# A change to a kernel

A Trainium2 kernel in Tile. Each change is traced through the code before it is run; then its result is given, and at the end why.

## The inputs

From the reference program:

~~~python
D_MODEL = 1024
BATCH = 1
SEQ = 256
DEPTH = 4
GRID_W = 64
CTX_LEN = 256
N_MIXERS = 3
N_A = (DEPTH + 2) // 3
N_B = (DEPTH + 1) // 3
N_C = DEPTH // 3
ALPHA = (2.0 * DEPTH) ** 0.25
BETA_INIT = (8.0 * DEPTH) ** -0.25
D_FF = 4 * D_MODEL
EPS = 1e-6
LN_EPS = 1e-5
H_A = 8
DK_A = D_MODEL // H_A
DV_A = D_MODEL // H_A
KEY_A = H_A * DK_A
VAL_A = H_A * DV_A
CONV_CH_A = 2 * KEY_A + VAL_A
IN_A = CONV_CH_A + VAL_A + 4 * H_A
CONV_K = 5
CHUNK_A = 64
H_B = 8
DH_B = D_MODEL // (2 * H_B)
DV_B = 2 * DH_B
QK_B = 2 * H_B * DH_B
IN_B = 2 * QK_B + H_B * DV_B
Q_BLOCK = 128
ROPE_BASE = 10000.0
H_C = 4
DQK_C = D_MODEL // (2 * H_C)
DV_C = D_MODEL // H_C
QK_C = H_C * DQK_C
VAL_C = H_C * DV_C
IN_C = 2 * QK_C + 2 * VAL_C + 4 * H_C
CHUNK_C = 64
kernel_name = 'hybrid_gdn_diffattn_mlstm_deepnorm_dit'
~~~

The reference program's inputs, by name, type and shape:

~~~text
x: float32 [1, 256, 1024]
c: float32 [1, 1024]
ctx: float32 [1, 256, 1024]
c_ctx: float32 [1024]
w_mod: float32 [4, 1024, 6144]
b_mod: float32 [4, 6144]
ln_g: float32 [4, 2, 1024]
ln_b: float32 [4, 2, 1024]
w_in_a: float32 [2, 1024, 4128]
conv_a: float32 [2, 5, 3072]
a_log_a: float32 [2, 2, 8]
dt_bias_a: float32 [2, 2, 8]
norm_a: float32 [2, 128]
w_out_a: float32 [2, 1024, 1024]
w_in_b: float32 [1, 1024, 3072]
lam_b: float32 [1, 4, 64]
subln_b: float32 [1, 128]
w_out_b: float32 [1, 1024, 1024]
w_in_c: float32 [1, 1024, 3088]
gate_bias_c: float32 [1, 4, 4]
norm_c: float32 [1, 1024]
w_out_c: float32 [1, 1024, 1024]
w1: float32 [4, 1024, 4096]
w2: float32 [4, 4096, 1024]
~~~

## The kernel

This version passes the check below. Parts that the changes do not touch are left out, as marked.

~~~python
import math
from contextlib import ExitStack
import numpy as np
import concourse.bass as bass
import concourse.tile as tile
from concourse import mybir
from concourse._compat import with_exitstack
F32 = mybir.dt.float32
F32R = mybir.dt.float32r
I32 = mybir.dt.int32
AF = mybir.ActivationFunctionType
ALU = mybir.AluOpType
AX = mybir.AxisListType
P = 128
D = 1024
NT = 512
NS = 256
DEPTH = 4
ALPHA = (2.0 * DEPTH) ** 0.25
EPS = 1e-6
LN_EPS = 1e-5
LAM_INIT = 0.8 - 0.6 * math.exp(-0.3)
NEG = -1.0e30
LO, HI = slice(0, NT), slice(NT, 2 * NT)
CTX = slice(0, NS)
LAT = slice(NS, NT)
STREAM = (CTX, LAT)
BOTH = (0, 1)
WPRI = 300
NU, NV = 32, 8
WRAW, WHL, WM = 3, 2, 4
KEEP = 4
NFIRST, NSTART = 4, 5
STARTTAGS = "dddoo"
SSTEP = 1
START_ORDER = "W0 W1 W2 M0 C0 m1 U00 n1 W3 U10 C1 U20 U30 W4 U01 m2 n2 U11 C2 U21 U31 U40 U41 m3 n3 U02 C3 U12 U22 U32 U42 U03 U13 U23 U33 U43"
MODTAG = "oos"
AHEAD = 1
MODS = ((0, 2, 3, 4, 7, 8, 10, 12, 13, 14, 16, 20, 22, 23, 24, 25, 26, 27, 28), (8, 11, 12, 14, 16, 20, 21, 22, 24, 28))
LAG = 1
UPLAG = 1, 0
TV = 4, 4, 4
VT = "dddo"
AM = 0, 1, 1, 1, 1, 1, 0, 0, 1, 1, 1, 0
MM = 1, 0, 2, 2, 2, 1, 0
PREP = 6
AW, KW = "wm", "raw"
CPRI = 200
VPRI = 200
QPRI = 200
SY = (2, 2)
QKIN = 0, 0
QKW = (6, 0)
GJ = 31
XY = 0, 0, 0, 0
APRI = 200
STAGS = "sds"
RPRI = 100
NORM = 0, 1, 12, 0, 12, 20, 18
VADD = 1, 2, 3
HACT = 1,
RACT = 1,
TAGS = "dddo"
TURNS = ((0, 4), (0, 4)), ((4, 8), (0, 1)), ((4, 8), (1, 2)), ((4, 8), (2, 4))
PACE = (((1, 1, 1, 1, 1, 1, 2), (2,)), ((1, 1, 3, 0, 1, 1, 2), (2,)))
QW = 1
JOBS = ('K03 K10 K11 K12 K13 Z00 Q00 Q01 Q02 Z01 Q03 Q10 Q11 Q12 Z02 Z03 Z10 V00 Z11 Q13 Z12 Z13 V10 V01 V02 V03 V11 V12 V13', 'K03 K10 Z00 K11 Q00 Q01 Q10 Z01 Z10 Z11 K12 K13 Q11 V00 Z02 Z03 Q02 V01 Z12 V02 V03 Q12 V10 Q03 Z13 V11 V12 V13 Q13')
ORDER = ((0, 1, 2, 3), (1, 0, 3, 2))
OFF = {}
_n = 0
for _name, _w in (("b_mod", 4 * 48), ("ln_g", 64), ("ln_b", 64), ("conv", 240), ("norm_a", 2), ("a_log", 32),
                  ("dt_bias", 32), ("subln", 1), ("lam", 256), ("gate_bias", 16), ("norm_c", 8), ("c", 16)):
    OFF[_name] = _n
    _n += _w
NPAR = _n
COFF = {}
_n = 0
for _name in ("ident", "tri_f", "tri_b", "neg_f", "neg_b", "ones"):
    COFF[_name] = _n
    _n += 128
NCONST = _n
QUAD = [(2 * d + b // 2, b % 2, d, b) for d in range(2) for b in range(4)]
def s32(n, s=32):
    return slice(s * n, s * n + s)
def c128(c):
    return slice(128 * c, 128 * c + 128)
def chain_of(*gens):
    for g in gens:
        yield from g
def span(streams):
    return slice(0, NT) if len(streams) == 2 else STREAM[streams[0]]
class Net:
    def __init__(self, ctx, tc, ins, out, layers, dbg):
        self.tc, self.nc, self.ins, self.out, self.dbg = tc, tc.nc, ins, out, dbg
        self.layers = layers
        mk = lambda name, bufs, **k: ctx.enter_context(tc.tile_pool(name=name, bufs=bufs, **k))
        self.const = mk("const", 1)
        self.small = mk("small", 2)
        self.wp = mk("wp", 3)
        self.up = mk("up", NU)
        self.dram = mk("dram", 2, space=bass.MemoryType.DRAM)
        self.psp = mk("psp", 1, space=bass.MemoryType.PSUM)
    def u(self, name, cols=1024):
        if cols <= NT:
            return self.up.tile([P, cols], F32, tag="v", name=name, bufs=NV)
        return self.up.tile([P, cols], F32, tag="u", name=name)
    def ps(self, name="psd", tag="d"):
        return self.psp.tile([P, NT], F32, tag=tag, name=name, bufs={"d": 3, "s": 3, "o": 2}[tag])
    def sm(self, name, n, bufs=2):
        return self.small.tile([P, n], F32, tag=name, name=name, bufs=bufs)
    def cst(self, name):
        return self.cons[:, COFF[name]:COFF[name] + 128]
    def par(self, name, i, n=1):
        return self.pars[:, OFF[name] + i:OFF[name] + i + n]
    def load(self, out, src):
        with self.tc.issue_after(self.asked) if self.asked is not None else ExitStack():
            return self.nc.sync.dma_start(out=out, in_=src).ins
    def wblock(self, src, keep=False, queue="sync", tag="raw"):
        nc = self.nc
        with self.tc.high_priority(offset=WPRI):
            raw = self.wp.tile([P, 1024], F32, tag=tag, name="raw", bufs={"raw": WRAW, "wm": WM}[tag])
            if queue == "sync":
                self.load(raw, src)
            else:
                getattr(nc, queue).dma_start(out=raw, in_=src)
            if keep:
                hi, lo = (self.u(n)[:, :].bitcast(F32R) for n in ("khi", "klo"))
            else:
                hi, lo = (self.wp.tile([P, 1024], F32R, tag=n, name=n, bufs=WHL)[:, :] for n in ("whi", "wlo"))
            nc.scalar.copy(hi, raw)
            nc.vector.tensor_tensor(out=lo, in0=raw, in1=hi.bitcast(F32), op=ALU.subtract)
        return hi, lo
    def dense(self, w, act, ps, streams=BOTH):
        nc = self.nc
        hi, lo = w
        c = span(streams)
        for k in range(8):
            rh, rl = act[k]
            s = c128(k)
            nc.tensor.matmul(ps[:, c], hi[:, s], rh[:, c], start=k == 0, stop=False)
            nc.tensor.matmul(ps[:, c], hi[:, s], rl[:, c], start=False, stop=False)
            nc.tensor.matmul(ps[:, c], lo[:, s], rh[:, c], start=False, stop=k == 7)
    def proj(self, src, act, streams=BOTH, w=None):
        ps = self.ps()
        self.dense(w or self.wblock(src), act, ps, streams)
        self.tick()
        return ps
    def heads(self, kind, j):
        w = self.ins["w_in_a"][j] if kind == 0 else self.ins[("", "w_qk_b", "w_qkog_c")[kind]]
        return [w[b] for b in ((8, 9, 10, 32, 11, 0), (0, 8, 1, 9, 2, 10), (0, 4, 1, 16, 5, 2))[kind]]
    def prepare_first(self, srcs, early=WHL):
        self.ahead = [self.wblock(s, keep=i >= early, tag=AW) for i, s in enumerate(srcs)]
    def proj_first(self, srcs, act, streams=BOTH):
        if self.start:
            return self.proj_start(srcs[:NSTART], act)
        ws = self.ahead
        pss = [self.ps(tag=t) for t in TAGS]
        def run(c, turns):
            for ks, bs in turns:
                for k in range(*ks):
                    for w, ps in list(zip(ws, pss))[slice(*bs)]:
                        yield from self.passes(w, act, ps, k, c)
# ... lines 163 to 174 left out
    def passes(self, w, act, ps, k, c):
        for i, (lhs, rhs) in enumerate(((w[0], act[k][0]), (w[0], act[k][1]), (w[1], act[k][0]))):
            self.nc.tensor.matmul(ps[:, c], lhs[:, c128(k)], rhs[:, c], start=k == 0 and i == 0, stop=k == 7 and i == 2)
            yield
    def proj_start(self, srcs, act):
        li, self.start = self.start[0], None
# ... lines 181 to 183 left out
        def fetch(q):
            ws = []
            for g in range(4):
                w = self.u("wm0") if q else self.wp.tile([P, 1024], F32, tag="wm", name="wm", bufs=WM)
                self.load(w, self.ins["w_mod"][li, q, g])
                ws.append(w)
            x = self.u("x0")
            r = self.load(x.rearrange("p (b t) -> p b t", b=2), self.ins["x"][:, 2 * q:2 * q + 2])
            if q == 3:
                self.asked = r
            parts.append((ws, x))
        def operand(q):
            self.mod_cols(li, mods[q], (q,))
            self.affine(li, None, li, 0, aff, 2 * q, 2)
            for s in BOTH:
                for _ in self.emit_h([parts[q][1].rearrange("p (b t) -> p b t", b=2)[:, :, STREAM[s]]], q, s, aff, act, step=SSTEP):
                    pass
# ... lines 201 to 224 left out
    def split(self, src, hi, lo):
        self.nc.scalar.copy(hi, src)
        self.nc.vector.tensor_tensor(out=lo, in0=src, in1=hi.bitcast(F32), op=ALU.subtract)
    def new_act(self, nm, n=8):
        r = []
        for _ in range(n):
            t = self.u(nm)
            r.append((t[:, HI].bitcast(F32R), t[:, LO].bitcast(F32R)))
        return r
    def new_h(self):
        pairs = [tuple(self.u(n).bitcast(F32R) for n in ("hh", "hl")) for _ in range(4)]
        return [(hi[:, c], lo[:, c]) for hi, lo in pairs for c in (LO, HI)] + pairs
    def setup(self):
        nc = self.nc
        self.cons = self.const.tile([P, NCONST], F32, name="cons")
        self.pars = self.const.tile([P, NPAR], F32, name="pars")
        nc.scalar.dma_start(out=self.pars, in_=self.ins["params"])
        nc.scalar.dma_start(out=self.cons, in_=self.ins["consts"])
        c16 = self.par("c", 0, 16)
        th = self.sm("th", 16, 1)
        nc.scalar.activation(th, c16, AF.Tanh, scale=0.5)
        nc.vector.scalar_tensor_tensor(out=th, in0=th, scalar=1.0, in1=c16, op0=ALU.add, op1=ALU.mult)
        self.sil = self.const.tile([P, 8, 38], F32, name="sil")
# ... lines 248 to 250 left out
        self.sel = self.const.tile([P, 8], F32, name="sel")
        nc.vector.tensor_reduce(out=self.sel, in_=self.cst("ident").rearrange("p (g x) -> p x g", g=4)[:, 0:8], op=ALU.add, axis=AX.X)
        self.onesd = self.const.tile([P, 128], F32, name="onesd")
        nc.vector.memset(self.onesd, 1.0 / D)
        self.bias = {}
        for v in (LN_EPS, EPS):
            self.bias[v] = self.const.tile([P, 1], F32, name=f"bias{len(self.bias)}")
            nc.vector.memset(self.bias[v], v)
        def scaled(name, src, f):
            t = self.const.tile([P, src.shape[1]], F32, name=name)
            nc.vector.tensor_scalar(out=t, in0=src, scalar1=f, scalar2=None, op0=ALU.mult)
            return t
        self.lng = scaled("lng", self.par("ln_g", 0, 64), -0.5)
        self.lnag = scaled("lnag", self.par("ln_g", 0, 64), -0.5 * ALPHA)
        self.lnab = scaled("lnab", self.par("ln_b", 0, 64), ALPHA)
        self.convh = scaled("convh", self.par("conv", 0, 240), 0.5)
        self.normh = scaled("normh", self.par("norm_a", 0, 2), 0.5)
        self.normch = scaled("normch", self.par("norm_c", 0, 8), 0.5)
        self.gsub = scaled("gsub", self.par("subln", 0), 1.0 - LAM_INIT)
        self.mod = {}
        self.hn = 0
        self.start = None
        self.asked = None
        self.lag = []
        self.region = ExitStack()
        self.behind = []
        self.chain = None
    def later(self, n, f, *a):
        self.lag.append([n, f, a])
    def tick(self):
        now = [e for e in self.lag if e[0] <= 1]
        self.lag = [[n - 1, f, a] for n, f, a in self.lag if n > 1]
        for _, f, a in now:
            f(*a)
    def flush(self):
        while self.lag:
            self.tick()
    def mod_chunk(self, li, q, u, n, ws, gs=range(4)):
        nc = self.nc
        if li not in self.mod:
            self.mod[li] = self.sm("mod", 96)
        if u == 0 and gs[0] == 0:
            self.mps = self.ps("modps", self.mod_tag)
        for g in gs:
            for i in range(2):
                r = 32 * (2 * (g % 2) + i)
                nc.tensor.matmul(self.mps[r:r + 32, :], self.sil[:, 2 * g + i, 6 - 2 * u:38 - 2 * u],
                                 ws[g][:, 512 * i:512 * i + 512], start=u == 0 and g < 2, stop=u == n - 1 and g >= 2,
                                 tile_position=(0, r))
        if u == n - 1 and gs[-1] == 3:
            sb = self.u("modsb", NT)
            nc.scalar.copy(sb, self.mps)
            return sb
    def mod_cols(self, li, sb, qs):
        nc = self.nc
        n = 2 * len(qs)
        pt = self.ps("modpt", "s")
        for t in range(4):
            nc.tensor.matmul(pt[:, n * t:n * t + n], sb[:, c128(t)], self.sel[:, 0:n], start=True, stop=True)
        for u, q in enumerate(qs):
            v = 2 if q < 4 else 1
            m = self.mod[li].rearrange("p (s j) -> p s j", s=2)
            bias = self.par("b_mod", li * 48, 48)
            for k in range(v):
                o, w = (8 * k + 2 * q, 2) if v == 2 else (4 * q, 4)
                nc.vector.tensor_tensor(out=m[:, :, o:o + w],
                                        in0=pt[:, 0:4 * n].rearrange("p (t x) -> p x t", t=4)[:, 2 * u:2 * u + 2, w * k:w * k + w],
                                        in1=bias[:, o:o + w].unsqueeze(1).to_broadcast([P, 2, w]), op=ALU.add)
    def mvec(self, li, s, j, b=0, n=8):
        o = 48 * s + 8 * j + b
        return self.mod[li][:, o:o + n]
    def affine(self, li, lnk, nli, j, ab=None, b0=0, n=8):
        nc = self.nc
        a, b = ab or (self.sm("affA", 16), self.sm("affB", 16))
        for s in BOTH:
            ss = slice(8 * s + b0, 8 * s + b0 + n)
            sh, sc = self.mvec(nli, s, j, b0, n), self.mvec(nli, s, j + 1, b0, n)
            if lnk is None:
                nc.vector.tensor_scalar(out=a[:, ss], in0=sc, scalar1=1.0, scalar2=None, op0=ALU.add)
                nc.vector.tensor_copy(b[:, ss], sh)
            else:
                o = (li * 2 + lnk) * 8
                nc.vector.scalar_tensor_tensor(out=a[:, ss], in0=sc, scalar=1.0, in1=self.lng[:, o:o + 8], op0=ALU.add, op1=ALU.mult)
                nc.vector.scalar_tensor_tensor(out=b[:, ss], in0=sc, scalar=1.0, in1=self.par("ln_b", o, 8), op0=ALU.add, op1=ALU.mult)
                nc.vector.tensor_tensor(out=b[:, ss], in0=b[:, ss], in1=sh, op=ALU.add)
        return a, b
    def emit_h(self, xs, p0, s, aff, act, r=None, step=2):
        nc = self.nc
        def low(t, hi, lo):
            for i in range(0, 2, step):
                e = slice(i, i + step)
                self.behind[1:] = [self.dve("tensor_tensor", out=lo[:, e], in0=t[:, e], in1=hi[:, e].bitcast(F32), op=ALU.subtract)]
        todo = None
        for p, x in enumerate(xs, p0):
            x = x.rearrange("p (b t) -> p b t", b=2) if len(x.shape) == 2 else x
            if r is not None:
                for i in range(0, 2, step):
                    self.dve("tensor_tensor", out=x[:, i:i + step], in0=x[:, i:i + step], in1=r.unsqueeze(1).to_broadcast([P, step, NS]), op=ALU.mult)
            hi, lo = (t.rearrange("p (b t) -> p b t", b=2)[:, :, STREAM[s]] for t in act[8 + p])
            t = self.u("hf", NT).rearrange("p (b t) -> p b t", b=2)
            for i in range(2):
                k = 8 * s + 2 * p + i
                A, B = (a[:, k:k + 1] for a in aff)
                self.behind[:1] = [nc.scalar.activation(hi[:, i], x[:, i], AF.Identity, bias=B, scale=A).ins]
                if i in HACT:
                    nc.scalar.activation(t[:, i], x[:, i], AF.Identity, bias=B, scale=A)
# ... lines 357 to 363 left out
    def load_res(self, first, streams):
        nc = self.nc
        self.xa = {}
        for s in streams:
            ts = [self.u("xa") for _ in range(2)]
            for i, t in enumerate(ts):
                src = self.ins["x"] if first else self.spill
                nc.gpsimd.dma_start(out=t.rearrange("p (b t) -> p b t", b=4), in_=src[:, 4 * i:4 * i + 4, STREAM[s]])
                if first:
                    nc.scalar.mul(t, t, ALPHA)
            self.xa[s] = ts
    def xs(self, s, b, n=1):
        return self.xa[s][b // 4][:, NS * (b % 4):NS * (b % 4 + n)]
    def residual(self, ps, li, j, b, s, acc=None):
        nc = self.nc
        x = self.xs(s, b)
        self.dve("scalar_tensor_tensor", out=x, in0=ps[:, STREAM[s]], scalar=self.mvec(li, s, j, b, 1), in1=x, op0=ALU.mult, op1=ALU.add)
        if acc is not None and 0 < b < 7:
            self.dve("tensor_tensor", out=acc, in0=self.xs(s, 0) if b == 1 else acc, in1=x, op=ALU.add)
    def layer_norm(self, li, lnk, s, acc, aff, act, spill=None, other=(), alone=False):
        nc = self.nc
        mu = self.ps("mu", "s")[:, CTX]
# ... lines 386 to 397 left out
        for _ in other:
# ... lines 399 to 422 left out
        nc.scalar.activation(r, r, AF.Exp, scale=-0.5)
# ... lines 424 to 452 left out
    def dve(self, name, **k):
        with self.tc.issue_after(self.chain[0]) if self.chain else ExitStack():
            i = getattr(self.nc.vector, name)(**k).ins
        if self.chain is not None:
            self.chain[:] = [i]
        return i
    def beside(self, norm, fill):
        for n in norm:
            for _ in range(n):
                if next(fill, True):
                    return
    def out_norm(self, srcs, operand, li, gate, lnk, streams, aff, act, spill=None, ahead=()):
        last = range(8 - KEEP, 8) if len(streams) == 2 else ()
        acc = {s: self.u("acc", NS) for s in streams}
        for b in range(8 - len(last)):
            if not last and ahead and b == PREP:
                self.prepare_first(ahead, 0)
            ps = self.proj(srcs[b], operand, streams)
            for s in streams:
                self.residual(ps, li, gate, b, s, acc[s])
        if lnk == 0 and li % 3 != 1:
            self.tc.keep_in_program_order(self.nc.scalar.preload_act_table_set("natural_log_exp_and_others"))
        kept = [self.wblock(srcs[b], keep=True, tag=KW) for b in last]
        norm = lambda s, *other: self.layer_norm(li, lnk, s, acc[s], aff, act, spill, *other)
        if not last:
            for s in streams:
                with self.tc.manual_schedule(engines={mybir.EngineType.DVE, mybir.EngineType.Activation}):
                    for _ in norm(s, (), True):
                        pass
            return
        def half(s):
            for b, w in zip(last, kept):
                ps = self.ps()
                for k in range(8):
                    yield from self.passes(w, operand, ps, k, STREAM[s])
                with self.tc.high_priority(offset=RPRI):
                    self.residual(ps, li, gate, b, s, acc[s])
        self.region.enter_context(self.tc.manual_schedule(engines={mybir.EngineType.PE}))
        for _ in half(0):
            pass
        self.chain = []
        if ahead:
            self.prepare_first(ahead)
        first, fill = norm(0), half(1)
        self.beside(first, fill)
        for _ in fill:
            pass
        self.norm = norm(1, first)
    def rsqrt_small(self, x, n, name):
        nc = self.nc
        y, t, h = (self.sm(name + k, n) for k in "yth")
        nc.vector.tensor_scalar(out=y.bitcast(I32), in0=x.bitcast(I32), scalar1=1, scalar2=None, op0=ALU.logical_shift_right)
        nc.vector.tensor_scalar(out=y.bitcast(I32), in0=y.bitcast(I32), scalar1=-1.0, scalar2=float(0x5F3759DF), op0=ALU.mult, op1=ALU.add)
        nc.vector.tensor_scalar(out=h, in0=x, scalar1=-0.5, scalar2=None, op0=ALU.mult)
        for _ in range(3):
            nc.vector.tensor_tensor(out=t, in0=y, in1=y, op=ALU.mult)
            nc.vector.tensor_tensor(out=t, in0=t, in1=h, op=ALU.mult)
            nc.vector.scalar_tensor_tensor(out=y, in0=t, scalar=1.5, in1=y, op0=ALU.add, op1=ALU.mult)
        return y
    def mlp(self, li, act, streams, aff, nact, spill, ahead):
        nc = self.nc
        cs = span(streams)
        us = [None] * 4
        def up(qt, f):
            if f == 0:
                us[qt] = self.new_act("u", 0)
            if qt == 0 and f == 0:
                first.extend(self.proj_first([self.ins["w1"][li, i] for i in range(8)], act, streams))
            ps = first.pop(0) if first else self.proj(self.ins["w1"][li, qt * 8 + f], act, streams)
            us[qt] += self.new_act("u", 1)
            hi, lo = us[qt][f]
            r = self.u("relu", NT)[:, cs]
            nc.scalar.activation(r, ps[:, cs], AF.Relu)
            nc.scalar.activation(r, r, AF.Square)
            self.split(r, hi[:, cs], lo[:, cs])
        first = []
        todo = [(qt, f) for qt in range(4) for f in range(8)]
        for qt in range(4):
            n = 8 + (UPLAG[len(streams) - 1] if qt < 3 else 0)
            while todo and todo[0][0] * 8 + todo[0][1] < 8 * qt + n:
                up(*todo.pop(0))
            if qt == 3:
                self.out_norm([self.ins["w2"][li, qt, b] for b in range(8)], us[qt], li, 5, 1, streams, aff(), nact, spill, ahead)
                break
            for b in range(8):
                ps = self.proj(self.ins["w2"][li, qt, b], us[qt], streams)
                for s in streams:
                    self.residual(ps, li, 5, b, s)
    def run(self):
        self.setup()
        L = self.layers
        act = self.new_h()
        self.start = L[:1]
        self.todo = [(li, q) for li in L for q in range(12)][4:]
        for n, li in enumerate(L):
            last = n == len(L) - 1
            need = not last
            kind, j = li % 3, li // 3
            streams = BOTH if need else (1,)
            self.mod_tag = MODTAG[kind]
            o = self.mix(kind, j, li, act, need)
            self.fill(len([c for c in self.todo if c[0] == li or need and c[0] == L[n + 1] and c[1] < 4]))
            self.fill(len(self.todo) % 4)
            self.flush()
            self.load_res(n == 0, streams)
            aff = self.affine(li, 0, li, 3)
            act = self.new_h()
            w = self.ins[("w_out_a", "w_out_b", "w_out_c")[kind]]
            self.out_norm([w[j, b] for b in range(8)], o, li, 2, 0, streams, aff, act,
                          ahead=[self.ins["w1"][li, f] for f in range(NFIRST)])
            nact, spill = None, None
            if not last:
                nact = self.new_h()
                spill = self.dram.tile([P, 8, NT], F32, tag="spill", name="spill")
# ... lines 567 to 570 left out
    def fill(self, n=1):
        for li, q in self.todo[:n]:
            self.tick()
            ws = []
            for g in range(4):
                ws.append(self.wp.tile([P, 1024], F32, tag="wm", name="wm", bufs=WM))
                self.load(ws[-1], self.ins["w_mod"][li, q, g])
            sb = self.mod_chunk(li, q, q % 4, 4, ws)
            if q % 4 == 3:
                self.later(1, self.mod_cols, li, sb, range(q - 3, q + 1))
        self.todo = self.todo[n:]
    def weave(self, n, dense, *gens):
        for f in dense:
            f()
            with self.tc.high_priority(offset=APRI):
                for _ in range(n):
                    for g in gens:
                        next(g, None)
        with self.tc.high_priority(offset=APRI):
            for g in gens:
                for _ in g:
                    pass
    def mix(self, kind, j, li, act, need):
        return getattr(self, ("gdn", "attention", "mlstm")[kind])(j, li, act, need)
# ... lines 595 to 598 left out
        nc.scalar.activation(e, e, AF.Exp, scale=-1.0)
# ... lines 600 to 610 left out
    def gdn_gates(self, j, ps, G):
        nc = self.nc
        rows = self.u("grow", NT)
# ... lines 614 to 623 left out
            nc.vector.tensor_tensor(out=dgh(a, c), in0=src[:, c, 0], in1=nat("dt_bias"), op=ALU.add)
# ... lines 625 to 651 left out
        drow = self.dram.tile([64, 128], F32, tag="gcd", name="gcd")
# ... lines 653 to 670 left out
        def silu():
            nc.scalar.activation(th, y, AF.Tanh)
            nc.vector.scalar_tensor_tensor(out=y, in0=th, scalar=1.0, in1=y, op0=ALU.add, op1=ALU.mult)
        self.later(1, silu)
        return out
    def norms(self, src, chunks, dst, i, mul, add):
        nc = self.nc
        a, b = 128 * chunks[0], 128 * chunks[-1] + 128
        sq = self.u("nsq", NT)
        nc.scalar.activation(sq[:, a:b], src[:, a:b], AF.Square)
        ps = self.ps("nps", "s")
        for c in chunks:
            nc.tensor.matmul(ps[:, c:c + 1], sq[:, c128(c)], self.cst("ones")[:, 0:1], start=True, stop=True)
        nc.vector.tensor_scalar(out=dst.rearrange("p (c h) -> p c h", c=4)[:, chunks[0]:chunks[-1] + 1, i],
                                in0=ps[:, chunks[0]:chunks[-1] + 1], scalar1=mul, scalar2=add, op0=ALU.mult, op1=ALU.add)
    def gdn_compact(self, comp, bn, hf):
        cv = comp.rearrange("p (i m) -> p m i", i=32)
        for q, lo, d, b in QUAD:
            o = 16 * lo + 8 * hf
            self.nc.scalar.copy(cv[s32(q), o:o + 8, :], bn[d][hf][s32(b), :, s32(b)])
    def gdn_inverse(self, bn, comp, g):
# ... lines 692 to 694 left out
        G = self.u("G")
        nc.vector.transpose(out=G[0:64].rearrange("p (i j) -> p i j", i=32), in_=comp[0:64].rearrange("p (i m) -> p i m", i=32))
        nc.vector.transpose(out=G[64:128].rearrange("p (j i) -> p i j", i=32), in_=comp[64:128].rearrange("p (i m) -> p i m", i=32))
        W = self.u("W")
# ... lines 699 to 716 left out
        R = [r.rearrange("p (x m) -> p m x", x=32) for r in (R1, R2)]
# ... lines 718 to 721 left out
        for d, b, q, lo in quad:
# ... lines 723 to 728 left out
        for d, b, q, lo in quad:
# ... lines 730 to 733 left out
        for _ in range(XY[2 * self.lastg + g]):
# ... lines 735 to 761 left out
        H = (slice(0, 64), slice(64, 128))
# ... lines 763 to 781 left out
        ss = st["ss"]
# ... lines 783 to 794 left out
    def gdn_chain(self, g, G, st, chunks):
# ... lines 796 to 802 left out
        def decay(c):
            e = E[c] = self.gc_row(G, c, g)
            ev = e.rearrange("p (d h t) -> p d h t", d=2, h=4)
            for d in range(2):
                nc.gpsimd.affine_select(out=ev[:, d], in_=ev[:, d], pattern=[[0, 4], [1 - 2 * d, 128]], base=0,
                                        channel_multiplier=2 * d - 1, compare_op=ALU.is_ge, fill=NEG)
            for d in range(2):
                for h in range(4):
                    nc.scalar.activation(ev[:, d, h], ev[:, d, h], AF.Exp, bias=col("ngc", c, d, h))
# ... lines 812 to 817 left out
        for c in range(4):
# ... lines 819 to 832 left out
            if c in chunks:
                if QKIN[self.lastg]:
                    self.gdn_qk(g, st, c, E[c])
                else:
                    st["ed"][c] = self.dram.tile([P, 1024], F32, tag=f"ed{g}{c}", name="ed", bufs=1)
# ... lines 838 to 842 left out
    def gdn_qk(self, g, st, c, e):
        nc = self.nc
        kq = st["kq"]
        qk = self.ps("qk", "s")
        for h in range(4):
            nc.tensor.matmul(qk[:, c128(h)], kq[h][:, c128(c)], kq[h][:, c128(4 + c)], start=True, stop=True)
        for d in range(2):
            x = e[:, 512 * d:512 * d + 512]
            nc.vector.tensor_tensor(out=x, in0=x, in1=qk, op=ALU.mult)
        st["qkm"][c] = self.dram.tile([P, 1024], F32, tag=f"qkm{g}{c}", name="qkm", bufs=1)
        nc.sync.dma_start(out=st["qkm"][c], in_=e)
    def gdn_qks(self, g, st, chunks):
        while len(st["qn"]) < 4:
            yield
        for c in chunks:
            while c not in st["ed"]:
                yield
            e = self.u("row")
            self.nc.gpsimd.dma_start(out=e, in_=st["ed"][c])
            self.gdn_qk(g, st, c, e)
            yield
    def gc_row(self, G, c, g, d=None, out=None):
        r0, n = (8 * (2 * c + g), 8) if d is None else (8 * (2 * c + g) + 4 * d, 4)
        e = self.u("row") if out is None else out
        self.nc.gpsimd.dma_start(out=e.rearrange("p (x t) -> p x t", x=n),
                                 in_=G["drow"][r0:r0 + n, :].unsqueeze(0).to_broadcast([P, n, 128]))
        return e
# ... lines 870 to 883 left out
    def gdn_scan(self, g, j, G, st, chunks):
# ... lines 885 to 889 left out
        for s in range(4):
# ... lines 891 to 899 left out
            if s == 0:
                X = [[vR(h, cc[d]) for h in range(4)] for d in range(2)]
            else:
# ... lines 903 to 909 left out
                X = [[xt[:, c128(4 * d + h)] for h in range(4)] for d in range(2)]
# ... lines 911 to 966 left out
            S = Sn
# ... lines 968 to 970 left out
    def gdn_norm(self, sx, st, ms, o):
        nc = self.nc
        q8 = slice(8 * sx, 8 * sx + 8)
        nc.vector.scalar_tensor_tensor(out=ms[:, q8], in0=ms[:, q8], scalar=1.0 / 128.0, in1=st["qe"][:, q8], op0=ALU.mult, op1=ALU.add)
        rs = self.rsqrt_small(ms[:, q8], 8, "orn")
        for i in range(8):
            nc.scalar.mul(o[:, c128(i)], o[:, c128(i)], rs[:, i:i + 1])
        st["on"][sx] = o
        yield
# ... lines 980 to 995 left out
    def gdn(self, j, li, act, need):
# ... lines 997 to 1002 left out
        G = {}
# ... lines 1004 to 1006 left out
        def k_job(g, i):
            st = sts[g]
            ps = pre.pop((8, i), None) if g == 0 else None
            ps = ps or self.proj(src[j, 8 + 4 * g + i], act)
            t = self.u("kq")
            st["kq"].append(t)
            self.conv_silu(j, 8 + 4 * g + i, ps, t[:, LO], BOTH)
            self.later(2, self.norms, t[:, LO], (0, 1, 2, 3), st["ss"], i, 1.0, EPS)
            self.later(2, st["kn"].append, i)
        def q_job(g, i):
            st = sts[g]
            while len(st["kq"]) <= i:
                st["kq"].append(self.u("kq"))
            ps = pre.pop((0, i), None) if g == 0 else None
            ps = ps or self.proj(src[j, 4 * g + i], act, streams)
            t = st["kq"][i]
            self.conv_silu(j, 4 * g + i, ps, t[:, HI], streams)
            self.later(2, self.norms, t[:, HI], chunks, st["qe"], i, EPS * 128.0, EPS * EPS * 128.0)
            self.later(QW, st["qn"].append, i)
        def v_job(g, i):
            st = sts[g]
            t = self.u("kv")
            st["kv"].append(t)
            ps = self.proj(src[j, 16 + 4 * g + i], act)
            v = self.conv_silu(j, 16 + 4 * g + i, ps, None, BOTH)
            self.later(2, natural, t, st, i, v)
        def natural(t, st, i, v):
            for half, m in ((0, st["kq"][i]), (1, v)):
                tp = self.ps("ktp", "s")
                for c in range(4):
                    nc.tensor.transpose(tp[:, c128(c)], m[:, c128(c)], self.cst("ident"))
                if half == 0:
                    nc.scalar.copy(t[:, LO], tp)
                else:
                    for c in range(4):
                        nc.scalar.mul(t[:, c128(4 + c)], tp[:, c128(c)], st["rinv"][:, 4 * c + i:4 * c + i + 1])
        def z_job(g, i):
            if i % 2 == 0:
                self.zt = self.u("z")
            z = self.zt[:, HI if i % 2 else LO][:, cs]
            ps = self.proj(src[j, 24 + 4 * g + i], act, streams)
            nc.scalar.activation(z, ps[:, cs], AF.Tanh, scale=0.5)
            nc.vector.scalar_tensor_tensor(out=z, in0=z, scalar=1.0, in1=ps[:, cs], op0=ALU.add, op1=ALU.mult)
            if i % 2:
                t = self.dram.tile([P, 2, NT], F32, tag=f"z{g}{i}", name="z", bufs=1)
                nc.sync.dma_start(out=t[:, :, cs], in_=self.zt.rearrange("p (i t) -> p i t", i=2)[:, :, cs])
                sts[g]["zd"].append(t)
        def z_load(g):
            for t in sts[g]["zd"]:
                z = self.u("z")
                nc.gpsimd.dma_start(out=z.rearrange("p (i t) -> p i t", i=2)[:, :, cs], in_=t[:, :, cs])
                sts[g]["z"].append(z)
            yield
# ... lines 1060 to 1062 left out
        def prep(g):
            while len(sts[g]["kn"]) < 4 or QKIN[self.lastg] and len(sts[g]["qn"]) < 4:
                yield
            self.gdn_prep(g, G, sts[g])
            yield
# ... lines 1068 to 1070 left out
        todo = [(dict(K=k_job, Q=q_job, Z=z_job, V=v_job)[f], int(g), int(i)) for f, g, i in JOBS[last].split()]
# ... lines 1072 to 1094 left out
        for n, _ in enumerate(sc[0]):
            if n >= LAG:
                next(sc[1])
        for _ in sc[1]:
            next(late, None)
        for _ in chain_of(late, *gate(1)):
            pass
        return sts[0]["o"] + sts[1]["o"]
    def v_block(self, src, act, evac):
        nc = self.nc
        pss = [self.ps(tag=t) for t in VT]
        for kp in range(4):
# ... lines 1107 to 1117 left out
            yield
    def rope_evac(self, ps, out, rope, scale):
        nc = self.nc
        nc.scalar.mul(out[:, CTX], ps[:, CTX], scale)
        sw = self.u("sw", NS)
        nc.vector.stream_shuffle(sw, ps[:, LAT], [(k + 16) % 32 for k in range(32)])
        nc.vector.scalar_tensor_tensor(out=out[:, LAT], in0=ps[:, LAT], scalar=scale, in1=rope[:, 0:NS], op0=ALU.mult, op1=ALU.mult)
        nc.vector.scalar_tensor_tensor(out=sw, in0=sw, scalar=scale, in1=rope[:, NS:2 * NS], op0=ALU.mult, op1=ALU.mult)
        nc.vector.tensor_tensor(out=out[:, LAT], in0=out[:, LAT], in1=sw, op=ALU.add)
# ... lines 1127 to 1131 left out
        for qt in range(4):
# ... lines 1133 to 1150 left out
    def att_values(self, h, res, v, o, ms):
# ... lines 1152 to 1165 left out
        for qt in range(4):
# ... lines 1167 to 1169 left out
        for qt in range(4):
            i = 4 * (h % 4) + qt
            nc.scalar.activation(o[:, c128(qt)], op[:, c128(qt)], AF.Square, accum_out=ms[:, i:i + 1])
        (nc.vector.tensor_copy if h >= TV[1] else nc.scalar.copy)(o, op)
        yield
    def att_finish(self, os, ms, res):
# ... lines 1176 to 1179 left out
        for i in range(4):
            for qt in range(4):
                x = os[i][:, c128(qt)]
                f = rs[:, 4 * i + qt:4 * i + qt + 1]
                if len(res) >= TV[2]:
                    nc.vector.tensor_scalar(out=x, in0=x, scalar1=f, scalar2=None, op0=ALU.mult)
                else:
                    nc.scalar.mul(x, x, f)
            tp = self.ps("otp", "s")
            for qt in range(4):
                nc.tensor.transpose(tp[:, c128(qt)], os[i][:, c128(qt)], self.cst("ident"))
            t = self.u("ao")
            hi, lo = t[:, HI].bitcast(F32R), t[:, LO].bitcast(F32R)
            nc.scalar.mul(hi, tp, self.gsub)
            nc.vector.scalar_tensor_tensor(out=lo, in0=tp, scalar=self.gsub, in1=hi.bitcast(F32), op0=ALU.mult, op1=ALU.subtract)
            res.append((hi, lo))
            yield
    def attention(self, j, li, act, need):
        nc = self.nc
        rope = self.u("rope", NT)
        nc.gpsimd.dma_start(out=rope, in_=self.ins["rope"])
        lam = self.par("lam", 0, 256)
        lt, ls, nlam = self.sm("lamt", 64, 1), self.sm("lams", 2, 1), self.sm("nlam", 1, 1)
        for i in range(2):
            nc.vector.scalar_tensor_tensor(out=lt, in0=lam[:, 128 * i:128 * i + 64], scalar=1.0, in1=lam[:, 128 * i + 64:128 * i + 128],
                                           op0=ALU.mult, op1=ALU.mult, accum_out=ls[:, i:i + 1])
        nc.scalar.activation(ls, ls, AF.Exp)
        nc.vector.tensor_tensor(out=nlam, in0=ls[:, 1:2], in1=ls[:, 0:1], op=ALU.subtract)
        nc.vector.tensor_scalar(out=nlam, in0=nlam, scalar1=-LAM_INIT, scalar2=None, op0=ALU.add)
        src = self.ins["w_qk_b"]
        first = self.proj_first(self.heads(1, j), act)
        qk, v, sc, om, out = {}, {}, {}, {}, []
        vals = [self.u("v") for _ in range(4)]
        def p_job(h, i):
            ps = first[2 * h + i] if 2 * h + i < NFIRST else self.proj(src[8 * i + h], act)
            if i == 0:
                qk[h] = self.u("qk")
            self.rope_evac(ps, qk[h][:, HI if i else LO], rope, 1.0 if i else 64.0 ** -0.5)
        def v_job(g):
            return self.v_block(self.ins["w_v_b"][g], act, lambda t, ps: nc.scalar.copy(vals[t][:, 512 * g:512 * g + 512], ps))
        def s_job(h):
            for sc[h] in self.att_scores(qk.pop(h), nlam):
                yield
        def t_job(h):
            if h % 4 == 0:
                om[h // 4] = [], self.sm("ams", 16)
            os, ms = om[h // 4]
            if h % 2 == 0:
                self.onat = self.u("onat")
            os.append(self.onat[:, 512 * (h % 2):512 * (h % 2) + 512])
            yield from self.att_values(h, sc.pop(h), vals, os[-1], ms)
        step = lambda g: lambda: next(g, None)
        P_ = lambda h: [lambda: p_job(h, 0), lambda: p_job(h, 1)] if h >= NFIRST // 2 else []
        V_ = lambda g: [step(v)] * 4 if (v := v_job(g)) else []
        M_ = lambda n: [lambda: self.fill(1)] * n
# ... lines 1235 to 1248 left out
    def mlstm_gates(self, ps, G):
        nc = self.nc
        ident = self.cst("ident")
        rows = self.u("mrow", NT)
# ... lines 1253 to 1298 left out
        drow = self.dram.tile([4, 2, 512], F32, tag="mdr", name="mdr")
# ... lines 1300 to 1309 left out
        nc.scalar.activation(em, em, AF.Exp, scale=-1.0)
        G.update(R=R, em=em, drow=drow)
    def mlstm_weights(self, h, q, k, G):
        nc = self.nc
        R = G["R"]
# ... lines 1315 to 1318 left out
        W = []
# ... lines 1320 to 1386 left out
    def mlstm(self, j, li, act, need):
# ... lines 1388 to 1396 left out
        def p_job(h, i):
            ps = pre.pop((h, i), None) or self.proj(src[4 * i + h], act)
            if i == 0:
                qk[h] = self.u("qk")
                nc.scalar.mul(qk[h][:, LO], ps, 128.0 ** -0.5)
            else:
                nc.scalar.copy(qk[h][:, HI], ps)
        def o_job(h, vb):
            ps = self.proj(src[8 + 2 * h + vb], act)
            if vb == 0:
                th[h] = self.u("mth")
            nc.scalar.activation(th[h][:, HI if vb else LO], ps, AF.Tanh, scale=0.5)
        def w_job(h):
            for W[h] in self.mlstm_weights(h, qk[h][:, LO], qk[h][:, HI], G):
                yield
        def t_job(h):
            hm[h] = self.u("hs"), self.sm("mms", 4, 4)
            yield from self.mlstm_values(h, W.pop(h), va, G, *hm[h])
        def f_job(h):
            yield from self.mlstm_finish(h, *hm[h], th.pop(h), out)
        def v_job(g):
            return self.v_block(self.ins["w_v_c"][g], act, lambda t, ps: nc.scalar.copy(
                va[t][:, 2 * g:2 * g + 2, 0:256], ps.rearrange("p (h v) -> p h v", h=2)))
        step = lambda g: lambda: next(g, None)
        P_ = lambda *hi: [lambda h=h, i=i: p_job(h, i) for h, i in hi]
        V_ = lambda g: [step(v)] * 4 if (v := v_job(g)) else []
        O_ = lambda *hs: [lambda h=h, vb=vb: o_job(h, vb) for h in hs for vb in range(2)]
        M_ = lambda n: [lambda: self.fill(1)] * n
# ... lines 1425 to 1436 left out
@with_exitstack
def kernel_body(ctx: ExitStack, tc: tile.TileContext, ins, out, layers=(0, 1, 2, 3), dbg=None, cls=Net):
    cls(ctx, tc, ins, out, layers, dbg).run()
def _cols(a):
    return np.ascontiguousarray(a.reshape(-1, P).T)
def _rep(a):
    return np.broadcast_to(a.reshape(1, -1), (P, a.size))
def _blocks(w):
    k, m = w.shape
    a = w.reshape(k // 1024, 8, P, m // P, P)
    return np.ascontiguousarray(a.transpose(3, 0, 2, 1, 4)).reshape(m // P, k // 1024, P, 1024)
def _moving(w):
    k, m = w.shape
    a = w.reshape(4, 2, P, m // 512, 512)
    return np.ascontiguousarray(a.transpose(3, 0, 2, 1, 4)).reshape(m // 512, 4, P, 1024)
def _consts():
    c = np.zeros((P, NCONST), np.float32)
    i = np.arange(P)
    put = lambda n, a: c.__setitem__((slice(None), slice(COFF[n], COFF[n] + a.shape[1])), a)
    put("ident", np.eye(P, dtype=np.float32))
    put("tri_f", (i[:, None] <= i[None, :]).astype(np.float32))
    put("tri_b", (i[:, None] >= i[None, :]).astype(np.float32))
    put("neg_f", np.where(i[:, None] <= i[None, :], 0.0, NEG).astype(np.float32))
    put("neg_b", np.where(i[:, None] >= i[None, :], 0.0, NEG).astype(np.float32))
    put("ones", np.ones((P, P), np.float32))
    t = np.arange(NS)
    pos = np.stack([t // 64, t % 64]).astype(np.float32)
    half = 32
    inv = (np.float32(10000.0) ** (-np.arange(0, half, 2, dtype=np.float32) / np.float32(half))).astype(np.float32)
    d = i % 64
    ang = pos[d // 32] * inv[d % 16][:, None]
    sign = np.where((d % 32) < 16, -1.0, 1.0).astype(np.float32)[:, None]
    return c, np.concatenate([np.cos(ang).astype(np.float32), np.sin(ang).astype(np.float32) * sign], 1)
def prepare(x, c, ctx, c_ctx, w_mod, b_mod, ln_g, ln_b, w_in_a, conv_a, a_log_a, dt_bias_a, norm_a, w_out_a,
            w_in_b, lam_b, subln_b, w_out_b, w_in_c, gate_bias_c, norm_c, w_out_c, w1, w2):
    f = {}
    tok = np.concatenate([ctx[0], x[0]], 0)
    f["x"] = np.ascontiguousarray(tok.T.reshape(8, P, NT).transpose(1, 0, 2))
    wm = w_mod.reshape(DEPTH, 4, 2, P, 12, 512)
    wq = np.concatenate([w_mod[:, :, 0:1024].reshape(DEPTH, 4, 2, P, 4, 256), w_mod[:, :, 1024:2048].reshape(DEPTH, 4, 2, P, 4, 256)], 5)
    f["w_mod"] = np.concatenate([wq, wm[:, :, :, :, 4:]], 4).transpose(0, 4, 1, 3, 2, 5).reshape(DEPTH, 12, 4, P, 1024)
    p = np.zeros((P, NPAR), np.float32)
    put = lambda n, a: p.__setitem__((slice(None), slice(OFF[n], OFF[n] + a.shape[1])), a)
    put("b_mod", _cols(b_mod))
    put("ln_g", _cols(ln_g))
    put("ln_b", _cols(ln_b))
    put("conv", np.ascontiguousarray(conv_a.reshape(2, 5, 24, P).transpose(3, 0, 2, 1)).reshape(P, 240))
    put("norm_a", _cols(norm_a))
    put("a_log", _rep(a_log_a))
    put("dt_bias", _rep(dt_bias_a))
    put("subln", _cols(subln_b))
    put("lam", _rep(lam_b))
    put("gate_bias", _rep(gate_bias_c))
    put("norm_c", _cols(norm_c))
    put("c", np.ascontiguousarray(np.stack([c_ctx, c[0]]).reshape(2, 8, P).transpose(2, 1, 0)).reshape(P, 16))
    f["params"] = p
    f["consts"], f["rope"] = _consts()
    ga = np.zeros((2, 1024, P), np.float32)
    ga[:, :, :32] = w_in_a[:, :, 4096:4128]
    f["w_in_a"] = np.stack([_blocks(np.concatenate([w_in_a[j, :, :4096], ga[j]], 1))[:, 0] for j in range(2)])
    f["w_qk_b"] = _blocks(w_in_b[0, :, :2048])[:, 0]
    f["w_v_b"] = _moving(w_in_b[0, :, 2048:])
    gc = np.zeros((1024, P), np.float32)
    gc[:, :16] = w_in_c[0, :, 3072:3088]
    f["w_qkog_c"] = _blocks(np.concatenate([w_in_c[0, :, :1024], w_in_c[0, :, 2048:3072], gc], 1))[:, 0]
    f["w_v_c"] = _moving(w_in_c[0, :, 1024:2048])
    f["w_out_a"] = np.stack([_blocks(w_out_a[j])[:, 0] for j in range(2)])
    f["w_out_b"] = _blocks(w_out_b[0])[None, :, 0]
    f["w_out_c"] = _blocks(w_out_c[0])[None, :, 0]
    f["w1"] = np.stack([_blocks(w1[i])[:, 0] for i in range(DEPTH)])
    f["w2"] = np.stack([_blocks(w2[i]).transpose(1, 0, 2, 3) for i in range(DEPTH)])
    return f
def kernel(**inputs):
    import concourse.bacc as _bacc
    from concourse.bass_utils import run_bass_kernel_spmd as _run
    arrays = prepare(**{k: np.asarray(v) for k, v in inputs.items()})
    nc = _bacc.Bacc("TRN2", target_bir_lowering=False, num_devices=1)
    ins, feed = {}, {}
    for name, a in arrays.items():
        a = np.ascontiguousarray(a)
        feed[f"in_{name}_dram"] = a
        ins[name] = nc.dram_tensor(f"in_{name}_dram", a.shape, mybir.dt.from_np(a.dtype), kind="ExternalInput").ap()
    out = nc.dram_tensor("out_0_dram", (P, 8, NS), F32, kind="ExternalOutput").ap()
# ... lines 1520 to 1525 left out
~~~

## The check

Each version is built for the chip and then run in the instruction-level simulator with its race detector on. The run must end, and the outputs must be finite and agree with the reference within bounds. A version can fail by a data race, a semaphore race, a deadlock, NaN or inf, wrong values, a read of memory that it has not written, or a refusal by the build. The simulator fills memory that was never written with NaN and refuses most reads of bytes that still belong to an earlier tile. Tile gives a tile its slot at its first write; tiles of one tag take their slots in the order in which the code first writes them, while other ready work may be reordered; a deadlock over slots is found when the kernel is built. The race detector takes semaphore waits and drains, with what follows from them, as order. Queue order serves between TensorE's matmuls and transposes, except in the row-tile case below; on another engine it does not order a compute instruction's write after an earlier compute instruction's read, whatever the distance. It also counts as data races, when nothing orders them, two engines on one PSUM bank and 32-partition quadrant, reads included; two matmuls from different row tiles of one tiling mode into one bank and quadrant; and two Pool instructions in which different Q7 cores both read or both write the same 16 partitions, the cores being counted from each operand's start partition. A wait on an engine's compute instruction covers its earlier compute instructions. Most reads of SBUF or PSUM bytes last written under another tensor's name are refused, padding included.

## Change 1, to the kernel above

~~~diff
--- before.py
+++ after.py
@@ -66,10 +66,13 @@
 QW = 1
 JOBS = ('K03 K10 K11 K12 K13 Z00 Q00 Q01 Q02 Z01 Q03 Q10 Q11 Q12 Z02 Z03 Z10 V00 Z11 Q13 Z12 Z13 V10 V01 V02 V03 V11 V12 V13', 'K03 K10 Z00 K11 Q00 Q01 Q10 Z01 Z10 Z11 K12 K13 Q11 V00 Z02 Z03 Q02 V01 Z12 V02 V03 Q12 V10 Q03 Z13 V11 V12 V13 Q13')
 ORDER = ((0, 1, 2, 3), (1, 0, 3, 2))
+ROWMOD = (2, 3)
+ROWPACE = {0: 0.9, 1: 0.9, 2: 1.0}
+ROWMIX = {1: 0.5, 2: 0.5}
 OFF = {}
 _n = 0
 for _name, _w in (("b_mod", 4 * 48), ("ln_g", 64), ("ln_b", 64), ("conv", 240), ("norm_a", 2), ("a_log", 32),
-                  ("dt_bias", 32), ("subln", 1), ("lam", 256), ("gate_bias", 16), ("norm_c", 8), ("c", 16)):
+                  ("dt_bias", 32), ("subln", 1), ("gate_bias", 16), ("norm_c", 8), ("c", 16)):
     OFF[_name] = _n
     _n += _w
 NPAR = _n
@@ -139,11 +142,15 @@
             s = c128(k)
             nc.tensor.matmul(ps[:, c], hi[:, s], rh[:, c], start=k == 0, stop=False)
             nc.tensor.matmul(ps[:, c], hi[:, s], rl[:, c], start=False, stop=False)
-            nc.tensor.matmul(ps[:, c], lo[:, s], rh[:, c], start=False, stop=k == 7)
+            self.mm = nc.tensor.matmul(ps[:, c], lo[:, s], rh[:, c], start=False, stop=k == 7).ins
     def proj(self, src, act, streams=BOTH, w=None):
         ps = self.ps()
         self.dense(w or self.wblock(src), act, ps, streams)
         self.tick()
+        self.credit += self.pace
+        while self.credit >= 1.0:
+            self.credit -= 1.0
+            self.row_step()
         return ps
     def heads(self, kind, j):
         w = self.ins["w_in_a"][j] if kind == 0 else self.ins[("", "w_qk_b", "w_qkog_c")[kind]]
@@ -268,6 +275,7 @@
         self.normch = scaled("normch", self.par("norm_c", 0, 8), 0.5)
         self.gsub = scaled("gsub", self.par("subln", 0), 1.0 - LAM_INIT)
         self.mod = {}
+        self.rows, self.row_ws, self.silr, self.credit, self.pace = [], [], None, 0.0, 0.0
         self.hn = 0
         self.start = None
         self.asked = None
@@ -288,7 +296,7 @@
     def mod_chunk(self, li, q, u, n, ws, gs=range(4)):
         nc = self.nc
         if li not in self.mod:
-            self.mod[li] = self.sm("mod", 96)
+            self.mod[li] = self.sm("mod", 96, 3)
         if u == 0 and gs[0] == 0:
             self.mps = self.ps("modps", self.mod_tag)
         for g in gs:
@@ -301,6 +309,49 @@
             sb = self.u("modsb", NT)
             nc.scalar.copy(sb, self.mps)
             return sb
+    def behind_mm(self, i):
+        self.tc.add_manual_dep(i.ins, self.mm.name, mybir.DependencyInfo(mybir.DependencyClass.NoSync, mybir.DependencyReason.DATA),
+                               reason="behind_mm")
+    def row_setup(self):
+        nc = self.nc
+        self.silr = [self.u("silr") for _ in BOTH]
+        for s in BOTH:
+            x, t = self.silr[s], self.u("silt")
+            self.behind_mm(nc.gpsimd.dma_start(out=x, in_=self.ins["c_rows"][s:s + 1].to_broadcast([P, D])))
+            nc.scalar.activation(t, x, AF.Tanh, scale=0.5)
+            nc.vector.scalar_tensor_tensor(out=x, in0=t, scalar=1.0, in1=x, op0=ALU.add, op1=ALU.mult)
+    def row_load(self):
+        if self.row_loads:
+            li, b = self.row_loads.pop(0)
+            w = self.wp.tile([P, D], F32, tag="wm", name="wrow", bufs=WM)
+            self.behind_mm(self.nc.gpsimd.dma_start(out=w, in_=self.ins["w_mod_rows"][ROWMOD.index(li), b]))
+            self.row_ws.append(w)
+    def row_step(self, n=1):
+        nc = self.nc
+        for _ in range(n):
+            if not self.rows:
+                return
+            if self.silr is None:
+                self.row_setup()
+                self.row_load()
+                self.row_load()
+            li, b, s, new, done = self.rows.pop(0)
+            if li not in self.mod:
+                self.mod[li] = self.sm("mod", 96, 3)
+            if new:
+                self.row_load()
+                self.row_w = self.row_ws.pop(0)
+            o = 48 * s + b
+            out = self.up.tile([P, D], mybir.dt.bfloat16, tag="v", name="rowp", bufs=NV)
+            nc.vector.scalar_tensor_tensor(out=out, in0=self.row_w, scalar=0.5, in1=self.silr[s], op0=ALU.mult, op1=ALU.mult,
+                                           accum_out=self.mod[li][:, o:o + 1])
+            if done:
+                o = 48 * s + b - 7
+                nc.vector.tensor_tensor(out=self.mod[li][:, o:o + 8], in0=self.mod[li][:, o:o + 8],
+                                        in1=self.par("b_mod", li * 48 + b - 7, 8), op=ALU.add)
+    def row_until(self, li, b):
+        while self.rows and (self.rows[0][0] < li or self.rows[0][0] == li and self.rows[0][1] < b):
+            self.row_step()
     def mod_cols(self, li, sb, qs):
         nc = self.nc
         n = 2 * len(qs)
@@ -528,10 +579,12 @@
         first = []
         todo = [(qt, f) for qt in range(4) for f in range(8)]
         for qt in range(4):
+            self.pace = ROWPACE.get(li, 0.0) if qt < 3 else 0.0
             n = 8 + (UPLAG[len(streams) - 1] if qt < 3 else 0)
             while todo and todo[0][0] * 8 + todo[0][1] < 8 * qt + n:
                 up(*todo.pop(0))
             if qt == 3:
+                self.row_until(li + 1, 48 if li + 1 == self.layers[-1] else 16)
                 self.out_norm([self.ins["w2"][li, qt, b] for b in range(8)], us[qt], li, 5, 1, streams, aff(), nact, spill, ahead)
                 break
             for b in range(8):
@@ -543,14 +596,22 @@
         L = self.layers
         act = self.new_h()
         self.start = L[:1]
-        self.todo = [(li, q) for li in L for q in range(12)][4:]
+        self.todo = [(li, q) for li in L if li not in ROWMOD for q in range(12)][4:]
+        for li in ROWMOD:
+            for b in range(48):
+                ss = BOTH if li < L[-1] or b < 16 else (1,)
+                self.rows += [(li, b, s, s == ss[0], b % 8 == 7) for s in ss]
+        self.row_loads = [(li, b) for li in ROWMOD for b in range(48)]
         for n, li in enumerate(L):
             last = n == len(L) - 1
             need = not last
             kind, j = li % 3, li // 3
             streams = BOTH if need else (1,)
             self.mod_tag = MODTAG[kind]
+            self.pace = ROWMIX.get(n, 0.0)
             o = self.mix(kind, j, li, act, need)
+            self.pace = 0.0
+            self.row_until(li + 1, 0)
             self.fill(len([c for c in self.todo if c[0] == li or need and c[0] == L[n + 1] and c[1] < 4]))
             self.fill(len(self.todo) % 4)
             self.flush()
@@ -1198,7 +1259,8 @@
         nc = self.nc
         rope = self.u("rope", NT)
         nc.gpsimd.dma_start(out=rope, in_=self.ins["rope"])
-        lam = self.par("lam", 0, 256)
+        lam = self.u("lam", NS)
+        nc.gpsimd.dma_start(out=lam, in_=self.ins["lam"].to_broadcast([P, NS]))
         lt, ls, nlam = self.sm("lamt", 64, 1), self.sm("lams", 2, 1), self.sm("nlam", 1, 1)
         for i in range(2):
             nc.vector.scalar_tensor_tensor(out=lt, in0=lam[:, 128 * i:128 * i + 64], scalar=1.0, in1=lam[:, 128 * i + 64:128 * i + 128],
@@ -1474,7 +1536,9 @@
     f["x"] = np.ascontiguousarray(tok.T.reshape(8, P, NT).transpose(1, 0, 2))
     wm = w_mod.reshape(DEPTH, 4, 2, P, 12, 512)
     wq = np.concatenate([w_mod[:, :, 0:1024].reshape(DEPTH, 4, 2, P, 4, 256), w_mod[:, :, 1024:2048].reshape(DEPTH, 4, 2, P, 4, 256)], 5)
-    f["w_mod"] = np.concatenate([wq, wm[:, :, :, :, 4:]], 4).transpose(0, 4, 1, 3, 2, 5).reshape(DEPTH, 12, 4, P, 1024)
+    f["w_mod"] = np.concatenate([wq, wm[:, :, :, :, 4:]], 4).transpose(0, 4, 1, 3, 2, 5).reshape(DEPTH, 12, 4, P, 1024)[:ROWMOD[0]]
+    f["w_mod_rows"] = np.stack([w_mod[li].T.reshape(48, P, D) for li in ROWMOD])
+    f["c_rows"] = np.stack([c_ctx, c[0]])
     p = np.zeros((P, NPAR), np.float32)
     put = lambda n, a: p.__setitem__((slice(None), slice(OFF[n], OFF[n] + a.shape[1])), a)
     put("b_mod", _cols(b_mod))
@@ -1485,7 +1549,7 @@
     put("a_log", _rep(a_log_a))
     put("dt_bias", _rep(dt_bias_a))
     put("subln", _cols(subln_b))
-    put("lam", _rep(lam_b))
+    f["lam"] = lam_b.reshape(1, NS)
     put("gate_bias", _rep(gate_bias_c))
     put("norm_c", _cols(norm_c))
     put("c", np.ascontiguousarray(np.stack([c_ctx, c[0]]).reshape(2, 8, P).transpose(2, 1, 0)).reshape(P, 16))
~~~

### Trace

1. The hunks, in order.
- Constants `ROWMOD`, `ROWPACE`, `ROWMIX`; "lam" leaves `OFF`, so `pars` shrinks by 256 columns (1024 B per partition).
- `dense` records its last matmul in `self.mm`; `proj` adds `credit`/`pace` and calls `row_step`.
- `setup` starts `rows`, `row_ws`, `silr`, `credit`, `pace`.
- Tag "mod" goes from 2 to 3 slots (384 B more).
- New `behind_mm`, `row_setup` (two "silr", two "silt", tag "u"), `row_load` (tag "wm", 4 slots, GpSimd DMA), `row_step` ("rowp", bf16 [128,1024], tag "v"; `accum_out` into `mod`), `row_until`.
- `mlp` sets `pace` and calls `row_until` before `out_norm`.
- `run` keeps layers 0 and 1 in `todo`, builds `rows` and `row_loads`.
- `attention` loads `lam` into a "v" tile.
- `prepare` cuts `w_mod` to two layers, adds `w_mod_rows`, `c_rows`, `lam`.

2. Values. `w_mod[li].T.reshape(48, P, D)` puts output column 128b+p on partition p of block b. `silr` becomes (tanh(c/2)+1)·c = 2·silu(c), and `scalar=0.5` restores silu. The sum over 1024 elements lands in `mod[:, 48s+b]`, the layout `mvec` reads as `48*s + 8*j + b`. `_cols(b_mod)` column `li*48+b` matches; at b=7 the add covers columns 48s..48s+7 with bias `li*48+0..7`. `c_rows` order (ctx, latent) matches `STREAM`. Does the bf16 `out` round the sum? The VectorE computes in fp32 internally and the accumulator target `mod` is F32; the Trainium skill does not say more on this form. Layer 3, stream 0, b≥16 is never written; `affine(3, 0, 3, 3)` loops `for s in BOTH` and reads `mvec(3, 0, 3)` = columns 24..39 of stream 0. Those bytes are unwritten under the new tile: a fault in the last layer, if the kernel gets built and runs that far.

3. Row counts. Layer 2 has 96 rows, layer 3 has 32+32 = 64. In `mlp(0)` with both streams, `UPLAG[1]` = 0: quarters 0..2 make 4+8+8 up projections through `proj` (four come from `proj_first`) and 24 down projections, 44 calls × 0.9 ≈ 39 rows, that is b = 0..19 of layer 2. `row_until(1, 16)` finds `rows[0][0]` = 2 and does nothing. `row_until(li + 1, 0)` after `mix` completes layer 2 before its `affine`; `row_until(2, 16)` and `row_until(3, 48)` precede `aff()`. Every column other than those of step 2 is traced before its reader.

4. Slots held on "wm". First `row_step`: `row_load` twice (W0, W1), then `new` loads W2 and pops W0. From then on `row_ws` always holds two loaded tiles whose readers are traced in later `row_step` calls; between an s=0 and an s=1 row `row_w` is a third. After 39 rows (19 pairs plus one s=0 row) three of four slots are held; after an even count, two. In either case at least two of `bufs=WM` = 4 slots wait on readers not yet traced.

5. Other users of "wm" in that window. `AW` is "wm": `prepare_first` runs `wblock(..., tag=AW)` four times. Each raw tile is read at once by `scalar.copy` and `tensor_tensor`, so one free slot lets them pass in turn, provided hi/lo get slots; i<2 use "whi"/"wlo" (2 slots), the rest "u". This alone can proceed with one slot.

6. `fill`. `todo` is layer 0 q=4..11 and layer 1 q=0..11. The fill after `mix` of layer 0 takes everything of layer 0 and layer 1 q<4, leaving (1,4)..(1,11): 8 entries, `8 % 4` = 0. Any entries left after layer 0 are consumed in layer 1, either by `M_` jobs in `attention` (the lines placing them are left out) or by the printed `self.fill(len([... c[0] == li ...]))` after `mix`. Each chunk allocates four "wm" tiles, `ws[0..3]`; if any chunk is left for layer 1, W(n), W(n+1) of the row stream are held beside it (rows remain through layer 1: about 57 of layer 2 plus 64).

7. Does `fill` need four slots together? `mod_chunk` reads `ws[g]` in two matmuls per g. With free slots A and B: ws0→A, ws1→B, matmuls g=0 release A, ws2→A, then ws3→B. With one free slot: ws0, matmuls g=0, release, ws1, and so on. A tile takes its slot at its first write and is released after its readers, and the matmuls of g depend only on `ws[g]`, `sil` and `mps`. So the step-4 suspicion does not close a cycle here: one free slot suffices, and at most three are held. In `row_step` itself, `row_load` of W(n+2) is traced when W(n−1) has had both readers, which depend on nothing later.

8. Manual ordering. `behind_mm` adds a NoSync edge between the DMA and an earlier matmul, with arguments (`i.ins`, `self.mm.name`). The documented form is `add_manual_dep(from_inst, to_inst.name, ...)`. The direction matters. If the DMA follows the matmul, all is forward. If the matmul `self.mm` follows the DMA: W(n+2)'s load needs a slot, freed by rows traced earlier, whose "rowp" needs a "v" slot; these do not wait on that matmul at first sight. The wording "from/to" does not settle which holds, so no finding rests on it. `self.mm` exists, since `proj` runs `dense` first.

9. Tag "u". Two "silr" tiles stay live from `mlp(0)` to the end of `mlp(2)`, cutting 32 slots to 30 through attention and mLSTM. In `mlp` at qt=3: `xa` 4, `us` 8, act 8 until the last up, `nact` 8, kept 8, ahead 4, silr 2: after act is released 4+8+8+8+4+2 = 34. Without silr 32, exactly `NU`. Order: `out_norm` first runs `proj` b=0..3, then `kept` takes 8 (4 xa + 8 us + 8 = 20, 22 with silr), `half(0)`, `prepare_first` takes 4 (26), `norm(0)` writes `nact` through `emit_h`, 8 tiles (34). `us` and `kept` are released only by `half(1)`, traced beside `norm(0)` under a manual PE schedule; kept pair b frees after its 24 passes. `half(1)` matmuls need only PSUM "d" slots, freed by `residual` on the DVE, and `self.chain` strings DVE instructions in trace order. If `emit_h`'s writes to `nact` tiles 31+ are chained before the `residual` of a block, the kept pairs of earlier blocks still free on PE alone: three "d" slots allow three blocks, six "u" slots back, more than the two lacking. Pacing lies in `layer_norm`, left out; no certain cycle.

10. `lam`: [1,256] broadcast to [128,256] F32, written before its reads, short-lived in "v". "rowp" is 2048 B, the size of a "v" slot. "mod" lives for layers 0/1, 2, 3: `mod[2]` appears in `mlp(0)` beside 0 and 1, three slots; `mod[3]` appears after `mod[0]` is last read.

11. Weighing. The read in step 2 is certain: the third-slot rotation puts `mod[3]` in `mod[0]`'s slot, and `sc`/`sh` columns 24..39 for s=0 still belong to that earlier tile. A slot deadlock from the tighter "u" and "wm" pools is possible and would come first, at build, but is not shown. The forecast is the stale read in `affine(3, 0, 3, 3)`.

Verdict before the run: it reads memory that it has not written, or goes out of bounds (chance of passing: 6 in 100).

### Result

The version read memory that it had not written, or went out of bounds.

~~~text
RuntimeError: Attempt to read data for sbuf tensor mod_15225 (id: 1807) accessed memory that's potentially conflicting with
  - mod_179 (line 113, id: 60)
~~~

## Trying a fix

Steps 2 and 11 found this: `mod_15225` is layer 3's "mod" tile, and `mod_179`, allocated at line 113, is layer 0's former holder of the slot. The skipped columns need initialised bytes; zeroing at allocation also serves any left-out reader and keeps the saved rows.

~~~diff
--- before.py
+++ after.py
@@ -339,4 +339,6 @@
             if li not in self.mod:
                 self.mod[li] = self.sm("mod", 96, 3)
+                if li == self.layers[-1]:
+                    nc.vector.memset(self.mod[li][:, 16:48], 0.0)
             if new:
                 self.row_load()
~~~

Layer 3 now writes all 96 columns: rows fill 0..15 and 48..95, the memset fills 16..47. `affine(3, 0, 3, 3)` then makes finite stream-0 factors that the latent-only tail has no use for. No slot or byte is added. The build evidently finished, so slot deadlock is less of a worry. A race or a value error from the bf16 `rowp` form, hidden until now, is the remaining risk. Chance of passing: 84 in 100.

The patched version passed the check.

The run confirms that writing columns 16..47 of layer 3's tile ends the refusal and that no second fault shows; the patched version was not run on a chip. The patch cures the fault, in that the bytes now hold defined values of their own tile; it likely changes no output. It keeps the useless stream-0 half of `affine(3, 0, 3, 3)` and adds one `memset`. "The skipped columns need initialised bytes" is too strong: `affine` could skip that stream instead. "no use for" rests on left-out lines of `layer_norm`.

## Why change 1 failed

The rule is the check's own: most reads of bytes last written under another tensor's name are refused, this one included, whatever becomes of the result. Before the change `mod_cols` protected these reads, since it wrote `m[:, :, o:o + w]` for both streams of every layer. On a chip the stale values would likely have been harmless: they reach columns 0..7 of `affA` and `affB`, while `emit_h` with `s` = 1 takes `k` of 8 or above.

The trace in hindsight. Step 2 decided it. Its "`mvec(3, 0, 3)` = columns 24..39" runs two reads together: that call gives columns 24..31, and `mvec(3, 0, 4)` gives 32..39.

Step 4's "`row_ws` always holds two loaded tiles" is false at the end: `row_loads` has 96 entries, so it holds one at b=46 of layer 3 and none at b=47.

Step 6's "leaving (1,4)..(1,11): 8 entries" holds only if the left-out lines of `gdn` fill at most 12 chunks in layer 0. `MODS[0]` has 19 entries, so if each places one `fill`, fewer are left. Step 3's four projections from `proj_first` and step 9's pacing also rested on left-out lines. Step 9's "to the end of `mlp(2)`" is too late: `row_until(3, 48)` traces the last row before that layer's `out_norm`, so its count of 34 with "silr" stands for `mlp(0)` and `mlp(1)` only. Step 11's naming of the slot's earlier holder as `mod[0]` is likely, not shown by printed lines alone.

The patched version keeps the "u" and "wm" pools and `behind_mm`, so the deadlock doubts of steps 7 to 9 close for this build; the direction of that edge stays open.

To carry over. When a change stops producing part of a tile, for example because one stream is unused in the last layer, list every reader of that tile and check its column range against what is still written. A loop over both streams reads the dropped columns even when its result is discarded.
